# Tensor-engine issue order of the sparse-attention score matmuls in the job loop

A Trainium2 kernel in raw Bass, reviewed for correctness before it was run.

## The reference

~~~python
import jax, jax.numpy as jnp
from jax import lax
import numpy as np
D_MODEL = 1024
BATCH = 1
SEQ = 256
DEPTH = 2
N_A_LAYERS = DEPTH // 2
N_B_LAYERS = DEPTH - N_A_LAYERS
NSA_HEADS = 16
NSA_HEAD_DIM = D_MODEL // NSA_HEADS
NSA_KV_GROUPS = 2
NSA_HEADS_PER_GROUP = NSA_HEADS // NSA_KV_GROUPS
NSA_KV_WIDTH = NSA_KV_GROUPS * NSA_HEAD_DIM
NSA_GATE_WIDTH = 3 * NSA_HEADS
NSA_IN_WIDTH = D_MODEL + 6 * NSA_KV_WIDTH + NSA_GATE_WIDTH
CMP_BLOCK = 32
CMP_STRIDE = 16
CMP_MLP_HIDDEN = 128
SLC_BLOCK = 64
SLC_TOPK = 16
WINDOW = 512
NSA_Q_BLOCK = 64
FORCE_BONUS = 1000.0
DIFF_HEADS = 8
DIFF_HEAD_DIM = D_MODEL // (2 * DIFF_HEADS)
DIFF_V_DIM = 2 * DIFF_HEAD_DIM
DIFF_Q_BLOCK = 128
ROPE_THETA = 500000.0
ROPE_FRACTION = 4
D_FF = 2816
DEEPNORM_ALPHA = (2 * DEPTH) ** 0.25
DEEPNORM_BETA = (8 * DEPTH) ** -0.25
NORM_EPS = 1e-5
NEG = -1e30
kernel_name = 'yoco_nsa_diffattn_macaron_deepnorm'
def partial_rope(x, positions):
    d = x.shape[-1]
    r = d // ROPE_FRACTION
    half = r // 2
    inv = ROPE_THETA ** (-jnp.arange(half, dtype=jnp.float32) * 2.0 / r)
    ang = positions.astype(jnp.float32)[:, None] * inv[None, :]
    cos = jnp.cos(ang)[:, None, :].astype(x.dtype)
    sin = jnp.sin(ang)[:, None, :].astype(x.dtype)
    x1 = x[..., :half]
    x2 = x[..., half:r]
    return jnp.concatenate([x1 * cos - x2 * sin, x1 * sin + x2 * cos, x[..., r:]], axis=-1)
def layer_norm(x, g, b):
    xf = x.astype(jnp.float32)
    mu = jnp.mean(xf, axis=-1, keepdims=True)
    var = jnp.mean(jnp.square(xf - mu), axis=-1, keepdims=True)
    return ((xf - mu) * lax.rsqrt(var + NORM_EPS) * g + b).astype(x.dtype)
def rms_norm(x, g):
    xf = x.astype(jnp.float32)
    return (xf * lax.rsqrt(jnp.mean(jnp.square(xf), axis=-1, keepdims=True) + NORM_EPS) * g).astype(x.dtype)
def post_norm(x, f, g, b):
    return layer_norm(DEEPNORM_ALPHA * x + f, g, b)
def swiglu(x, w_gate, w_up, w_down):
    return (jax.nn.silu(x @ w_gate) * (x @ w_up)) @ w_down
def compress(k, pos_emb, w1, b1, w2):
    B, S, G, Dh = k.shape
    n_c = (S - CMP_BLOCK) // CMP_STRIDE + 1
    idx = np.arange(n_c)[:, None] * CMP_STRIDE + np.arange(CMP_BLOCK)[None, :]
    blocks = k[:, idx] + pos_emb[:, None, :]
    blocks = jnp.swapaxes(blocks, 2, 3).reshape(B, n_c, G, CMP_BLOCK * Dh)
    return jax.nn.gelu(blocks @ w1 + b1) @ w2
def cmp_to_slc_matrix(n_c, n_sel):
    c0 = np.arange(n_c)[:, None] * CMP_STRIDE
    s0 = np.arange(n_sel)[None, :] * SLC_BLOCK
    ov = np.minimum(c0 + CMP_BLOCK, s0 + SLC_BLOCK) - np.maximum(c0, s0)
    return (np.clip(ov, 0, None) / CMP_BLOCK).astype(np.float32)
def nsa_mixer(x, w_in, pos_k, w1_k, b1_k, w2_k, pos_v, w1_v, b1_v, w2_v, w_out, positions):
    B, S, _ = x.shape
    H, G, Hg, Dh = NSA_HEADS, NSA_KV_GROUPS, NSA_HEADS_PER_GROUP, NSA_HEAD_DIM
    QB = NSA_Q_BLOCK
    proj = x @ w_in
    cuts = [int(c) for c in np.cumsum([D_MODEL] + [NSA_KV_WIDTH] * 6)]
    q, kc, vc, ks, vs, kw, vw, gates = jnp.split(proj, cuts, axis=-1)
    q = q.reshape(B, S, H, Dh) * (Dh ** -0.5)
    q_rot = partial_rope(q, positions)
    kv = lambda t: t.reshape(B, S, G, Dh)
    k_cmp = compress(kv(kc), pos_k, w1_k, b1_k, w2_k)
    v_cmp = compress(kv(vc), pos_v, w1_v, b1_v, w2_v)
    n_c = k_cmp.shape[1]
    n_sel = S // SLC_BLOCK
    k_blocks = partial_rope(kv(ks), positions).reshape(B, n_sel, SLC_BLOCK, G, Dh).transpose(0, 3, 1, 2, 4)
    v_blocks = kv(vs).reshape(B, n_sel, SLC_BLOCK, G, Dh).transpose(0, 3, 1, 2, 4)
    pad = ((0, 0), (WINDOW, 0), (0, 0), (0, 0))
    kw_pad = jnp.pad(partial_rope(kv(kw), positions), pad)
    vw_pad = jnp.pad(kv(vw), pad)
    cmp_end = jnp.asarray(np.arange(n_c) * CMP_STRIDE + CMP_BLOCK - 1)
    overlap = jnp.asarray(cmp_to_slc_matrix(n_c, n_sel))
    k_top = min(SLC_TOPK, n_sel)
    nqb = S // QB
    bi = jnp.arange(B)[:, None, None, None]
    gi = jnp.arange(G)[None, None, :, None]
    blk = jnp.arange(n_sel)
    def to_blocks(t):
        return jnp.moveaxis(t.reshape(B, nqb, QB, G, Hg, Dh), 1, 0)
    def step(args):
        qc, qr, i = args
        t = i * QB + jnp.arange(QB)
        vis = cmp_end[None, :] <= t[:, None]
        s = jnp.einsum('bqghd,bcgd->bqghc', qc, k_cmp).astype(jnp.float32)
        s = jnp.where(vis[None, :, None, None, :], s, NEG)
        p_cmp = jax.nn.softmax(s, axis=-1) * jnp.any(vis, axis=-1)[None, :, None, None, None]
        o_cmp = jnp.einsum('bqghc,bcgd->bqghd', p_cmp.astype(v_cmp.dtype), v_cmp)
        cur = t // SLC_BLOCK
        imp = jnp.einsum('bqghc,cn->bqgn', p_cmp, overlap)
        forced = (blk[None] == 0) | (blk[None] == cur[:, None]) | (blk[None] == cur[:, None] - 1)
        valid = blk[None] <= cur[:, None]
        imp = jnp.where(valid[None, :, None, :], imp + jnp.where(forced, FORCE_BONUS, 0.0)[None, :, None, :], NEG)
        _, sel = lax.top_k(imp, k_top)
        k_sel = k_blocks[bi, gi, sel]
        v_sel = v_blocks[bi, gi, sel]
        key_pos = sel[..., None] * SLC_BLOCK + jnp.arange(SLC_BLOCK)
        ok = key_pos <= t[None, :, None, None, None]
        s = jnp.einsum('bqghd,bqgnkd->bqghnk', qr, k_sel).astype(jnp.float32)
        s = jnp.where(ok[:, :, :, None], s, NEG)
        p = jax.nn.softmax(s.reshape(s.shape[:4] + (-1,)), axis=-1).reshape(s.shape)
        o_slc = jnp.einsum('bqghnk,bqgnkd->bqghd', p.astype(v_sel.dtype), v_sel)
        start = i * QB
        k_win = lax.dynamic_slice_in_dim(kw_pad, start, QB + WINDOW, axis=1)
        v_win = lax.dynamic_slice_in_dim(vw_pad, start, QB + WINDOW, axis=1)
        kpos = start - WINDOW + jnp.arange(QB + WINDOW)
        okw = (kpos[None] <= t[:, None]) & (kpos[None] > t[:, None] - WINDOW) & (kpos[None] >= 0)
        s = jnp.einsum('bqghd,bkgd->bqghk', qr, k_win).astype(jnp.float32)
        s = jnp.where(okw[None, :, None, None, :], s, NEG)
        p = jax.nn.softmax(s, axis=-1)
        o_win = jnp.einsum('bqghk,bkgd->bqghd', p.astype(v_win.dtype), v_win)
        return o_cmp, o_slc, o_win
    outs = lax.map(step, (to_blocks(q), to_blocks(q_rot), jnp.arange(nqb)))
    o_cmp, o_slc, o_win = [jnp.moveaxis(o, 0, 1).reshape(B, S, H, Dh) for o in outs]
    g = jax.nn.sigmoid(gates.reshape(B, S, 3, H))[..., None]
    o = g[:, :, 0] * o_cmp + g[:, :, 1] * o_slc + g[:, :, 2] * o_win
    return o.reshape(B, S, D_MODEL) @ w_out
def shared_kv(x, w_kv, positions):
    B, S, _ = x.shape
    k, v = jnp.split(x @ w_kv, [D_MODEL], axis=-1)
    k = k.reshape(B, S, 2, DIFF_HEADS, DIFF_HEAD_DIM)
    k1 = partial_rope(k[:, :, 0], positions)
    k2 = partial_rope(k[:, :, 1], positions)
    return k1, k2, v.reshape(B, S, DIFF_HEADS, DIFF_V_DIM)
def diff_mixer(x, k1, k2, v, w_q, lq1, lk1, lq2, lk2, subln_g, w_out, positions, lambda_init):
    B, S, _ = x.shape
    H, Dh, QB = DIFF_HEADS, DIFF_HEAD_DIM, DIFF_Q_BLOCK
    q = (x @ w_q).reshape(B, S, 2, H, Dh) * (Dh ** -0.5)
    q1 = partial_rope(q[:, :, 0], positions)
    q2 = partial_rope(q[:, :, 1], positions)
    lam = (jnp.exp(jnp.sum(lq1.astype(jnp.float32) * lk1.astype(jnp.float32)))
           - jnp.exp(jnp.sum(lq2.astype(jnp.float32) * lk2.astype(jnp.float32))) + lambda_init)
    nqb = S // QB
    to_blocks = lambda t: jnp.moveaxis(t.reshape(B, nqb, QB, H, Dh), 1, 0)
    kpos = jnp.arange(S)
    def step(args):
        q1b, q2b, i = args
        t = i * QB + jnp.arange(QB)
        mask = (kpos[None, :] <= t[:, None])[None, None]
        def attn_map(qb, k):
            s = jnp.einsum('bqhd,bkhd->bhqk', qb, k).astype(jnp.float32)
            return jax.nn.softmax(jnp.where(mask, s, NEG), axis=-1)
        a = attn_map(q1b, k1) - lam * attn_map(q2b, k2)
        return jnp.einsum('bhqk,bkhe->bqhe', a.astype(v.dtype), v)
    o = lax.map(step, (to_blocks(q1), to_blocks(q2), jnp.arange(nqb)))
    o = jnp.moveaxis(o, 0, 1).reshape(B, S, H, DIFF_V_DIM)
    o = rms_norm(o, subln_g) * (1.0 - lambda_init)
    return o.reshape(B, S, D_MODEL) @ w_out
def setup_inputs(seed: int = 0) -> dict:
    key = jax.random.key(seed)
    ks = jax.random.split(key, 32)
    f32 = jnp.float32
    nrm = lambda k, shape, scale: jax.random.normal(k, shape, f32) * scale
    D, F, Dh = D_MODEL, D_FF, NSA_HEAD_DIM
    L_flat = CMP_BLOCK * Dh
    return {
        'x': nrm(ks[0], (BATCH, SEQ, D), 1.0),
        'ffn1_w_gate': nrm(ks[1], (DEPTH, D, F), D ** -0.5),
        'ffn1_w_up': nrm(ks[2], (DEPTH, D, F), D ** -0.5),
        'ffn1_w_down': nrm(ks[3], (DEPTH, F, D), F ** -0.5 * DEEPNORM_BETA),
        'ffn2_w_gate': nrm(ks[4], (DEPTH, D, F), D ** -0.5),
        'ffn2_w_up': nrm(ks[5], (DEPTH, D, F), D ** -0.5),
        'ffn2_w_down': nrm(ks[6], (DEPTH, F, D), F ** -0.5 * DEEPNORM_BETA),
        'ln_g': 1.0 + nrm(ks[7], (DEPTH, 3, D), 0.02),
        'ln_b': nrm(ks[8], (DEPTH, 3, D), 0.02),
        'a_w_in': nrm(ks[9], (N_A_LAYERS, D, NSA_IN_WIDTH), D ** -0.5),
        'a_cmp_pos_k': nrm(ks[10], (N_A_LAYERS, CMP_BLOCK, Dh), 0.02),
        'a_cmp_w1_k': nrm(ks[11], (N_A_LAYERS, L_flat, CMP_MLP_HIDDEN), L_flat ** -0.5),
        'a_cmp_b1_k': nrm(ks[12], (N_A_LAYERS, CMP_MLP_HIDDEN), 0.02),
        'a_cmp_w2_k': nrm(ks[13], (N_A_LAYERS, CMP_MLP_HIDDEN, Dh), CMP_MLP_HIDDEN ** -0.5),
        'a_cmp_pos_v': nrm(ks[14], (N_A_LAYERS, CMP_BLOCK, Dh), 0.02),
        'a_cmp_w1_v': nrm(ks[15], (N_A_LAYERS, L_flat, CMP_MLP_HIDDEN), L_flat ** -0.5),
        'a_cmp_b1_v': nrm(ks[16], (N_A_LAYERS, CMP_MLP_HIDDEN), 0.02),
        'a_cmp_w2_v': nrm(ks[17], (N_A_LAYERS, CMP_MLP_HIDDEN, Dh), CMP_MLP_HIDDEN ** -0.5),
        'a_w_out': nrm(ks[18], (N_A_LAYERS, D, D), D ** -0.5 * DEEPNORM_BETA),
        'b_w_kv_shared': nrm(ks[19], (D, 2 * D), D ** -0.5),
        'b_w_q': nrm(ks[20], (N_B_LAYERS, D, D), D ** -0.5),
        'b_lambda_q1': nrm(ks[21], (N_B_LAYERS, DIFF_HEAD_DIM), 0.1),
        'b_lambda_k1': nrm(ks[22], (N_B_LAYERS, DIFF_HEAD_DIM), 0.1),
        'b_lambda_q2': nrm(ks[23], (N_B_LAYERS, DIFF_HEAD_DIM), 0.1),
        'b_lambda_k2': nrm(ks[24], (N_B_LAYERS, DIFF_HEAD_DIM), 0.1),
        'b_subln_g': 1.0 + nrm(ks[25], (N_B_LAYERS, DIFF_V_DIM), 0.02),
        'b_w_out': nrm(ks[26], (N_B_LAYERS, D, D), D ** -0.5 * DEEPNORM_BETA),
    }
def reference(x, ffn1_w_gate, ffn1_w_up, ffn1_w_down, ffn2_w_gate, ffn2_w_up, ffn2_w_down,
              ln_g, ln_b, a_w_in, a_cmp_pos_k, a_cmp_w1_k, a_cmp_b1_k, a_cmp_w2_k,
              a_cmp_pos_v, a_cmp_w1_v, a_cmp_b1_v, a_cmp_w2_v, a_w_out,
              b_w_kv_shared, b_w_q, b_lambda_q1, b_lambda_k1, b_lambda_q2, b_lambda_k2,
              b_subln_g, b_w_out):
    S = x.shape[1]
    positions = jnp.arange(S)
    k1 = k2 = v = None
    for layer in range(DEPTH):
        x = post_norm(x, 0.5 * swiglu(x, ffn1_w_gate[layer], ffn1_w_up[layer], ffn1_w_down[layer]),
                      ln_g[layer, 0], ln_b[layer, 0])
        if layer < N_A_LAYERS:
            mix = nsa_mixer(x, a_w_in[layer], a_cmp_pos_k[layer], a_cmp_w1_k[layer], a_cmp_b1_k[layer],
                            a_cmp_w2_k[layer], a_cmp_pos_v[layer], a_cmp_w1_v[layer], a_cmp_b1_v[layer],
                            a_cmp_w2_v[layer], a_w_out[layer], positions)
        else:
            j = layer - N_A_LAYERS
            lambda_init = 0.8 - 0.6 * float(np.exp(-0.3 * layer))
            mix = diff_mixer(x, k1, k2, v, b_w_q[j], b_lambda_q1[j], b_lambda_k1[j], b_lambda_q2[j],
                             b_lambda_k2[j], b_subln_g[j], b_w_out[j], positions, lambda_init)
        x = post_norm(x, mix, ln_g[layer, 1], ln_b[layer, 1])
        x = post_norm(x, 0.5 * swiglu(x, ffn2_w_gate[layer], ffn2_w_up[layer], ffn2_w_down[layer]),
                      ln_g[layer, 2], ln_b[layer, 2])
        if layer == N_A_LAYERS - 1:
            k1, k2, v = shared_kv(x, b_w_kv_shared, positions)
    return x
_drawn_inputs = setup_inputs
def setup_inputs(seed=0):
    import zlib
    import numpy as np
    out = dict(_drawn_inputs(seed))
    spreads = {}
    factors = {'a_cmp_pos_k': 23.298,
     'a_cmp_w1_k': 2.775,
     'a_cmp_b1_k': 64.0,
     'a_cmp_w2_k': 2.895,
     'a_cmp_pos_v': 8.0,
     'a_cmp_b1_v': 8.0,
     'b_lambda_q1': 8.0,
     'b_lambda_k1': 8.0,
     'b_subln_g': 27.523}
    for name, (base, spread) in spreads.items():
        noise = np.random.default_rng([zlib.crc32(name.encode()), seed]).standard_normal(out[name].shape)
        drawn = base * np.exp(spread * noise) if base else spread * noise
        out[name] = __import__('jax').numpy.asarray(drawn.astype(out[name].dtype))
    for name, factor in factors.items():
        out[name] = (out[name] * factor).astype(out[name].dtype)
    return out
~~~

## The kernel before

This version passed the check below.

Parts that the change does not touch are left out, as marked.

~~~python
from contextlib import ExitStack
import concourse.bass as bass
from concourse import mybir
F32 = mybir.dt.float32
F32R = mybir.dt.float32r
BF16 = mybir.dt.bfloat16
ALU = mybir.AluOpType
ACT = mybir.ActivationFunctionType
AX = mybir.AxisListType
P = 128
SEQ, D, FF, DEPTH = 256, 1024, 2816, 2
TOKS = SEQ // P
KT = D // P
FT = FF // P
NSA_HEADS, NSA_GROUPS, DH = 16, 2, 64
CMP_BLOCK, CMP_STRIDE, HID = 32, 16, 128
N_CMP = (SEQ - CMP_BLOCK) // CMP_STRIDE + 1
SLC_BLOCK, SLC_TOPK, WINDOW = 64, 16, 512
DIFF_HEADS, DIFF_V = 8, 128
ROT = DH // 4
KV_COLS = 6 * NSA_GROUPS * DH + 3 * NSA_HEADS
ALPHA = (2 * DEPTH) ** 0.25
EPS = 1e-5
NEG = -1e30
LAMBDA_INIT = 0.8 - 0.6 * 0.7408182206817179
assert SEQ // SLC_BLOCK <= SLC_TOPK and SEQ <= WINDOW
assert TOKS == 2 and KT == 8
C_COS, C_SIN, C_CMP, C_ANY, C_HEAD, C_COLS = 0, 32, 64, 96, 98, 106
KC, VC, KS, VS, KW, VW, GT = 0, 128, 256, 384, 512, 640, 768
SLOTS = 4
UNIT = 2048
G_FULL = FF // 512
HALF = FF - 512 * G_FULL
UNITS_GU = 4 * G_FULL + 2
UNITS_DOWN = FT // 2
UNITS_FFN = UNITS_GU + UNITS_DOWN
DOWN_GROUPS = [[0, 1, 2], [3, 4, 5, 6], [7, 8, 9, 10]]
assert HALF == 256 and DOWN_GROUPS[-1][-1] == UNITS_DOWN - 1
STAGES = ["ffn0", "nsa_in", "nsa_out", "ffn1", "kv", "ffn2", "diff_q", "diff_out", "ffn3"]
STAGE_UNITS = {"nsa_in": 8, "nsa_out": 4, "kv": 8, "diff_q": 4, "diff_out": 4}
STAGE_UNITS.update({f"ffn{i}": UNITS_FFN for i in range(4)})
NORM_OF = {"ffn0": 0, "nsa_out": 1, "ffn1": 2, "ffn2": 3, "diff_out": 4, "ffn3": 5}
# ... lines 43 to 52 left out
NSA_JOBS, NSA_TURNS = attention_jobs(NSA_HEADS // 2)
DIFF_JOBS, DIFF_TURNS = attention_jobs(DIFF_HEADS // 2)
TILE0_DONE = {"nsa": (14, 15), "diff": (7, 9)}
DIFF_NORM_STEP = {0: 6, 1: 8, 2: 12}
OUT_LOW_STEPS = {8: (0,), 9: (1, 2), 10: (3,), 11: (4, 5), 12: (6,), 13: (7,)}
DIFF_OUT_STEPS = {9: (0,), 10: (1,), 11: (2,), 12: (3,), 13: (4,)}
PCT_STEPS = (3, 7)
COMPRESSED_SHARE_STEPS = (2, 13)
SECOND_COMPRESSED = {2: range(0, 3), 3: range(3, 6), 4: range(6, 8)}
LATE_PARTS = {"nsa": {6: (0,), 9: (1,), 11: (2,), 13: (3,)}}
DIFF_EARLY = [("kr", tok, part) for tok in range(TOKS) for part in range(4)] + [("ks", 0, 0), ("ks", 0, 1), ("qr", 0, 0),
                                                                               ("qr", 0, 1)]
DIFF_LATE = {0: ((("ks", 0, 2), ("qr", 0, 2)), (("ks", 0, 3), ("qr", 0, 3))), 1: ((("ks", 1, 0),), (("ks", 1, 1),)),
             2: ((("qr", 1, 0),), (("qr", 1, 1),)), 3: ((("ks", 1, 2),), ()), 4: ((), (("ks", 1, 3),)),
             6: ((("qr", 1, 2),), (("qr", 1, 3),))}
DIFF_QUERY_STEPS = {0: (4, 5), 1: (6,), 2: (7,)}
# ... lines 69 to 73 left out
def ends_turn(jobs, j, turn):
    return j >= 0 and jobs[j][3] and jobs[j][0] == turn
def ends_turn_at(jobs, j):
    return j >= 0 and jobs[j][3]
def jobs_through(jobs, turn):
    return sum(job[0] <= turn for job in jobs)
def count_events():
# ... lines 81 to 96 left out
    for stage in STAGES:
        if stage.startswith("ffn"):
            pair("h", stage)
        if stage == "nsa_in":
# ... lines 101 to 103 left out
            four("qr", "nsa", 0)
            for i, _, tr, pv in job_steps(NSA_JOBS):
                if i == 0:
                    pair("q", 1)
# ... lines 108 to 116 left out
        if stage == "diff_q":
            turn.extend([(name, "diff", tok, part) for name, tok, part in DIFF_EARLY])
            for i, _, tr, pv in job_steps(DIFF_JOBS):
                first, second = DIFF_LATE.get(i, ((), ()))
                turn.extend([(name, "diff", tok, part) for name, tok, part in first])
# ... lines 122 to 132 left out
UNIT_OF, FILL_OF, TURN_OF, SPLIT_OF = count_events()
# ... lines 134 to 140 left out
N_UNITS = UNIT_OF["ffn3"] + UNITS_FFN
SUMS_FFN = 2 * (G_FULL - 1) + 1
# ... lines 143 to 152 left out
def build_program(nc, x_in, x_turned, const, squares_in, w_gate_up, w_downs, ln_g, ln_b, w_in, w_out_a,
                  cmp_pos, cmp_w1, cmp_b1, cmp_w2, w_kv, w_q, lambdas, subln_g, w_out_b, out):
    with ExitStack() as ctx:
        def sb(name, shape, dt=F32, scope=ctx):
            return scope.enter_context(nc.sbuf_tensor(name, shape, dt))
        def sem(name):
            return ctx.enter_context(nc.semaphore(name))
# ... lines 160 to 240 left out
        acc = ctx.enter_context(nc.psum_tensor("acc", [P, 4, 512], F32))
        trb = ctx.enter_context(nc.psum_tensor("trb", [P, 2, 512], F32))
        aux = ctx.enter_context(nc.psum_tensor("aux", [P, 2, 512], F32))
# ... lines 244 to 334 left out
        def _(sp):
            def load_x(tok):
                sp.dma_start(x[:, tok, :], x_in[tok * P:(tok + 1) * P, :]).then_inc(x_landed[tok], 16)
            def load(n, src, freed=None):
                if freed is not None:
                    sp.wait_ge(lo_ready, freed)
                elif n >= SLOTS:
# ... lines 342 to 407 left out
        def _(pool):
# ... lines 409 to 419 left out
            def load_norm(k):
                if k:
                    pool.wait_ge(x_ready, 2 * k)
                if k in (1, 4):
                    kind, jobs = ("nsa", NSA_JOBS) if k == 1 else ("diff", DIFF_JOBS)
                    pool.wait_ge(tr_full, TURN_OF["p", kind, len(jobs) - 1] + 1)
                for j, w in enumerate((ln_g, ln_b)):
# ... lines 427 to 526 left out
        def _(act):
            def split_unit(n, slot, in_count, used):
                act.wait_ge(raw_in[slot], in_count)
                if used is not None:
                    act.wait_ge(unit_used, used)
                k, c = unit_shape(n)
# ... lines 533 to 702 left out
            compressed_exp(0)
            for i, sc, tr, pv in job_steps(NSA_JOBS):
                if tr:
                    copy_p("nsa", i - 2)
                for part in LATE_PARTS["nsa"].get(i, ()):
                    copy_heads(("qr", "nsa"), 1, part, nqs)
                if sc:
                    exps("nsa", NSA_JOBS, i, 0)
                if i == 5:
                    compressed_exp(1)
# ... lines 713 to 747 left out
            split_parts(n0 + 5, range(4))
            for i, sc, tr, pv in job_steps(DIFF_JOBS):
                for name, tok, part in DIFF_LATE.get(i, ((), ()))[0]:
                    copy_keys_or_queries(name, tok, part)
                if sc:
                    exps("diff", DIFF_JOBS, i, len(NSA_JOBS))
                if tr:
                    copy_joined(i - 2)
# ... lines 756 to 761 left out
                if i in range(8, 12):
                    split_parts(n0 + 7, (i - 8,))
                if pv >= 0 and DIFF_JOBS[pv][3]:
                    squares_of(DIFF_JOBS[pv][0])
            x_high("diff_o", 1)
            act.wait_ge(out_hi, 14)
# ... lines 768 to 776 left out
        def _(dve):
# ... lines 778 to 817 left out
            def norm(stage, tok, meanwhile=None):
# ... lines 819 to 831 left out
                link(dve.scalar_tensor_tensor(x[:, tok, :], y[:, tok, :], total[:, tok, 1:2], norm_gb[:, 0, :],
                                              ALU.subtract, ALU.mult))
                if meanwhile is not None:
                    meanwhile()
                dve.wait_ge(rstd_ready, 2 * k + tok + 1)
# ... lines 837 to 1064 left out
            def nsa_mix(turn):
                tok, g = NSA_TURNS[turn]
                h0 = g * 8
                heads = slice(h0, h0 + 8)
                dve.wait_ge(exp_done, jobs_through(NSA_JOBS, turn))
                link(dve.reciprocal(share[:, :, 0:8], sums[:, tok, :, heads]))
                link(dve.tensor_tensor(share[:, :, 0:8], share[:, :, 0:8],
# ... lines 1072 to 1085 left out
            compressed_shift(0)
            for i, sc, tr, pv in job_steps(NSA_JOBS):
                if sc:
                    maxima(NSA_JOBS, i, 0, score_bank[i % 3])
                if i in PCT_STEPS:
                    copy_compressed(PCT_STEPS.index(i))
                if pv >= 1 and NSA_JOBS[pv - 1][3]:
                    nsa_add(NSA_JOBS[pv - 1][0])
                if i == 0:
                    copy_queries(1)
# ... lines 1096 to 1099 left out
                if i == 5:
                    compressed_shift(1)
                if pv >= 0 and NSA_JOBS[pv][3]:
                    nsa_mix(NSA_JOBS[pv][0])
                if i in TILE0_DONE["nsa"]:
                    x_low("nsa_o", 0, [TILE0_DONE["nsa"].index(i)])
# ... lines 1106 to 1168 left out
            def join_maps(i):
                _, tok, heads, _ = DIFF_JOBS[i]
                width = P * (tok + 1)
                hs = slice(heads[0], heads[-1] + 1)
                dve.wait_ge(exp_done, len(NSA_JOBS) + i + 1)
                link(dve.reciprocal(share[:, 1, hs], sums[:, tok, 1, hs]))
                link(dve.scalar_tensor_tensor(share[:, 0, hs], sums[:, tok, 0, hs], lam[:, 3:4], share[:, 1, hs],
# ... lines 1176 to 1188 left out
            def diff_norm(turn):
# ... lines 1190 to 1192 left out
                dve.tensor_tensor(to.rearrange("p (k d) -> p k d", d=DIFF_V), o.rearrange("p (k d) -> p k d", d=DIFF_V),
                                  bc(rms[:, 2, turn, :].unsqueeze(2), P, 4, DIFF_V), ALU.mult).then_inc(turn_mixed, 1)
            for i, sc, tr, pv in job_steps(DIFF_JOBS):
                if sc:
                    maxima(DIFF_JOBS, i, len(NSA_JOBS), diff_bank[i])
                if i - 1 in TILE0_DONE["diff"]:
                    x_low("diff_o", 0, [TILE0_DONE["diff"].index(i - 1)])
# ... lines 1200 to 1207 left out
                for turn in range(len(DIFF_TURNS) - 1):
                    if i == DIFF_NORM_STEP[turn]:
                        diff_norm(turn)
                if ends_turn_at(DIFF_JOBS, pv - 1):
                    diff_sums(DIFF_JOBS[pv - 1][0])
                for q in OUT_LOW_STEPS.get(i, ()):
                    split_parts(n0 + 6 + q // 4, (q % 4,))
# ... lines 1215 to 1220 left out
        def _(pe):
# ... lines 1222 to 1258 left out
            def turn_blocks(t, bank, blocks, wait):
                if wait is not None:
                    pe.wait_ge(tr_free[bank], wait)
                for j, b in enumerate(blocks):
# ... lines 1263 to 1282 left out
            def group(tok, e, n0, js, emit, between=None, operand=None, inner=None):
                open_acc(e)
                between = dict(between or {})
                if operand is not None:
                    copied(*operand, 0)
                    second = 1 if emit is columns_unit else 2
# ... lines 1289 to 1291 left out
            def wide_unit(n, half, banks, second_banks=None):
                hi, lo = weights(w_hi, n), weights(w_lo, n)
                for b, bank in enumerate(banks):
                    if b == 2 and second_banks is not None:
                        second_banks()
                    cols = slice(b * P, (b + 1) * P)
# ... lines 1298 to 1323 left out
            def ffn_stage(stage, turn_rest, operand, next_x):
# ... lines 1325 to 1360 left out
                for i, js in enumerate(DOWN_GROUPS):
# ... lines 1362 to 1367 left out
                    if stage == "ffn3" and i == len(DOWN_GROUPS) - 1:
                        for half in range(2):
                            for j in js:
# ... lines 1371 to 1373 left out
                                    ins = emit(n0 + UNITS_GU + j, j, 1, [half])
                                if half:
                                    ins.then_inc(unit_used, 1)
                            if not half:
                                ins.then_inc(half_full, 1)
                        continue
                    ins = run_units(1, n0 + UNITS_GU, js, emit, between={
                        2: lambda: turn_x(stage, 0)} if next_x and i == len(DOWN_GROUPS) - 1 else None)
                    if i == len(DOWN_GROUPS) - 1:
                        finish(1, ins)
            def last_quarters(n, j):
                hi, lo = weights(w_hi, n), weights(w_lo, n)
                for quarter, bank in enumerate((acc[:, 3, 0:256], aux[:, 0, 0:256])):
                    cols = slice(512 + quarter * 256, 768 + quarter * 256)
                    if quarter:
                        pe.wait_ge(stats_ready, 2 * NORM_OF["ffn3"] + 1)
                    for k in range(2):
                        kt = 2 * j + k
                        ins = three(bank, ht_hi[:, kt, P:2 * P], ht_lo[:, kt, P:2 * P], hi[:, k, cols], lo[:, k, cols],
                                    quarter == 1 and k == 0, k == 1)
                    if quarter == 0:
                        ins.then_inc(half_full, 1)
                return ins
            def nsa_out_stage():
                n0, e = UNIT_OF["nsa_out"], FILL_OF["nsa_out", 0, 0]
                emit = rows_unit(xt_hi, xt_lo, KT)
                def turn_o():
                    pe.wait_ge(turn_mixed, len(NSA_TURNS))
                    turn_wide(("x", "nsa_o", 1), nq[:, 1, :])
                pe.wait_ge(exp_done, len(NSA_JOBS))
                group(0, e, n0, range(4), emit, {3: turn_o}, ("x", "nsa_o", 0))
                group(1, e + 1, n0, range(4), emit, {2: lambda: turn_x("nsa_out", 0)}, ("x", "nsa_o", 1))
            def scores(jobs, i, bank, q_t, key_t):
                _, tok, heads, _ = jobs[i]
                width = P * (tok + 1)
                k = 0
                for h in heads:
                    for m in range(2):
                        for part in range(2):
                            pe.matmul(bank[:, k * width:(k + 1) * width], q_t(h, m)[:, tok * P:(tok + 1) * P],
                                      key_t(h, m, part)[:, 0:width], start=(part == 0), stop=False)
                        ins = pe.matmul(bank[:, (k + 1) * width - P:(k + 1) * width], id_bf[:], diag_bf[:],
                                        start=False, stop=True)
                        k += 1
                ins.then_inc(score_full, 1)
            def turn_p(kind, i, base):
                pe.wait_ge(exp_done, base + i + 1)
                turn(("p", kind, i), [probs[:, i % 3, j * P:(j + 1) * P] for j in range(4)])
            def values(kind, jobs, j, v_of, width, first, per_turn):
                turn_no, tok, heads, last = jobs[j]
                if j == 3 or ends_turn_at(jobs, j - 1):
                    first(turn_no)
                copied("p", kind, j)
                k = 0
                for h in heads:
                    for m in range(2):
                        for kb in range(tok + 1):
                            ins = pe.matmul(acc[:, 2 + m, (h % per_turn) * width:(h % per_turn + 1) * width],
                                            turned_probs[:, j % 2, k * P:(k + 1) * P], v_of(h, m, kb), start=(kb == 0),
                                            stop=(kb == tok))
                            k += 1
                if last:
                    ins.then_inc(turn_full, 1)
            def warm_up(n):
                for _ in range(n):
                    pe.matmul(aux[:, 0, 0:P], diag_bf[:], diag_bf[:], start=True, stop=True)
            pe.wait_ge(warm_ready, 1)
            warm_up(40)
            ffn_stage("ffn0", lambda: None, ("x", "start"), True)
            n0 = UNIT_OF["nsa_in"]
            def turn_kc(b):
                pe.wait_ge(k_dup, 2)
                turn(("kc", b), [y[:, tok, b * 256 + g * P:b * 256 + (g + 1) * P] for g in range(NSA_GROUPS)
                                 for tok in range(TOKS)])
            def turn_kr(m):
                pe.wait_ge(beside_ready, 2)
                turn(("kr", m), [beside[tok][:, 2 * m + g].rearrange("p s d -> p (s d)").bitcast(F32)
                                 for g in range(NSA_GROUPS) for tok in range(TOKS)])
            def swap_halves(name, of, src):
                t = TURN_OF[name]
                copied(*of)
                pe.wait_ge(tr_free[t % 2], t // 2)
                pe.matmul(trb[:, t % 2], swap, src, start=True, stop=True).then_inc(tr_full, 1)
            def hidden(b, k, of):
                if k == 0:
                    copied("kc", b)
                    pe.wait_ge(w1_in, 32)
                w = w1k if b == 0 else w1v[:]
                pairs = CMP_BLOCK // 2
                for pair in range(k * pairs // of, (k + 1) * pairs // of):
                    ins = pe.matmul(aux[:, b, 0:2 * N_CMP], w[:, pair, :], blk[:, b, pair, :], start=(pair == 0),
                                    stop=(pair == pairs - 1))
                if k == of - 1:
                    ins.then_inc(hid_full, 1)
            def second_layer():
                pe.wait_ge(hid_ready, 1)
                pe.matmul(aux[:, 0, 64:64 + 2 * N_CMP], w2k2[:].rearrange("p r d -> p (r d)"), hid[:, 0, :],
                          start=True, stop=True).then_inc(cmp_full, 1)
                pe.wait_ge(cmp_ready, 1)
                for g in range(NSA_GROUPS):
                    ins = pe.matmul(aux[:, 1, 64 + g * DH:64 + (g + 1) * DH],
                                    hid_rep[:, g].rearrange("p h c -> p (h c)"), w2_sb[:, 1, :], start=True, stop=True)
                ins.then_inc(cmp_full, 1)
            def turn_q(tok):
                pe.wait_ge(acc_free, FILL_OF["nsa_in", 1, tok] + 1)
                turn_wide(("q", tok), nq[:, tok, :])
            def turn_heads(name, tok, part, k):
                pe.wait_ge(beside_ready, k + 1)
                turn((*name, tok, part), [beside[k][:, 4 * part + j].rearrange("p s d -> p (s d)").bitcast(F32)
                                          for j in range(4)])
            def compressed_scores(tok, pairs=range(NSA_HEADS // 2)):
                if pairs[0] == 0:
                    for part in range(2):
                        copied("q", tok, part)
                    if tok == 0:
                        pe.wait_ge(cmp_ready, 3)
                for pair in pairs:
                    ins = pe.matmul(aux[:, tok, pair * 32:(pair + 1) * 32], nqt[:, pair, tok * P:(tok + 1) * P],
                                    kcb[:, pair // 4].rearrange("p r c -> p (r c)"), start=True, stop=True)
                if pairs[-1] == NSA_HEADS // 2 - 1:
                    ins.then_inc(cs_full, 1)
            e = FILL_OF["nsa_in", 0, 0]
            group(0, e, n0, range(4), columns_unit, None, ("x", "ffn0", 0), {3: {2: lambda: turn_x("ffn0", 1)}})
            group(1, e + 1, n0, range(4), columns_unit, None, ("x", "ffn0", 1))
            group(0, e + 2, n0 + 4, range(4), columns_unit, {2: lambda: turn_kc(0), 3: lambda: turn_kc(1)},
                  inner={3: {k: lambda k=k: hidden(0, k, 4) for k in range(4)}})
            group(1, e + 3, n0 + 4, range(4), columns_unit,
                  {1: lambda: turn_q(0), 2: lambda: (turn_kr(0), turn_kr(1)),
                   3: lambda: (second_layer(), *(swap_halves(("ks", m), ("kr", m),
                                                             nks[:, 0, m].rearrange("p g t -> p (g t)"))
                                                 for m in range(2)))},
                  inner={j: {k: lambda j=j, k=k: hidden(1, 4 * j + k, 8) for k in range(4)} for j in range(2)})
            compressed_scores(0)
            for part in range(4):
                turn_heads(("qr", "nsa"), 0, part, 2)
            def nsa_first(turn_no):
                tok, g = NSA_TURNS[turn_no]
                if turn_no:
                    pe.wait_ge(cmp_read, turn_no)
                else:
                    pe.wait_ge(cs_copied, 2)
                if g == 0:
                    copied("pc", tok)
                pe.matmul(aux[:, 1], pct[:, 2 * tok + g, :], vcb[:, g].rearrange("p h d -> p (h d)"), start=True,
                          stop=True).then_inc(cmp_out, 1)
                if turn_no:
                    pe.wait_ge(turn_read, turn_no)
            pe.wait_ge(masks_ready, 2)
            pe.wait_ge(acc_free, e + 3)
            def nsa_scores(i):
                if i < 8 and i % 2 == 0:
                    copied("qr", "nsa", 0, i // 2)
                if 8 <= i < 24 and i % 4 == 0:
                    copied("qr", "nsa", 1, i // 4 - 2)
                if i >= 3:
                    pe.wait_ge(exp_done, i - 2)
                both_maps(i)
            def masks(maps):
                return diag_bf[:].unsqueeze(1).broadcast_to([P, maps, P])
            def both_maps(i):
                _, tok, heads, _ = NSA_JOBS[i]
                bank = score_bank[i % 3]
                if tok == 0:
                    pe.matmul(bank.rearrange("p (m c) -> p m c", c=P), id_bf[:], masks(4), start=True, stop=False)
                for k, h in enumerate(heads):
                    both = bank[:, 2 * k * P:2 * (k + 1) * P] if tok == 0 else bank
                    both = both.rearrange("p (m c) -> p m c", m=2)
                    for part in range(2):
                        ins = pe.matmul(both, nqs[:, h, tok * P:(tok + 1) * P],
                                        nks[:, part, :, h // 8, 0:P * (tok + 1)], start=(tok == 1 and part == 0),
                                        stop=(tok == 0 and part == 1 and h == heads[-1]))
                if tok == 1:
                    ins = pe.matmul(both[:, :, P:2 * P], id_bf[:], masks(2), start=False, stop=True)
                ins.then_inc(score_full, 1)
            for i, sc, tr, pv in job_steps(NSA_JOBS):
                if i == 0:
                    for m in range(2):
                        copied("ks", m)
                if i == 2:
                    pe.wait_ge(cs_copied, 1)
                if sc and not ends_turn_at(NSA_JOBS, pv - 2):
                    nsa_scores(i)
                if i == 0:
                    turn_q(1)
                if i in SECOND_COMPRESSED:
                    compressed_scores(1, SECOND_COMPRESSED[i])
                if tr:
                    turn_p("nsa", i - 2, 0)
                if i in PCT_STEPS:
                    tok = PCT_STEPS.index(i)
                    pe.wait_ge(cexp_done, tok + 1)
                    turn(("pc", tok), [cs[:, tok, 8 * g:8 * g + 8].rearrange("p h c -> p (h c)") for g in range(NSA_GROUPS)])
                for part in LATE_PARTS["nsa"].get(i, ()):
                    turn_heads(("qr", "nsa"), 1, part, 3)
                if ends_turn_at(NSA_JOBS, pv - 1) and i + 1 < len(NSA_JOBS):
                    nsa_scores(i + 1)
                if pv >= 0:
                    values("nsa", NSA_JOBS, pv,
                           lambda h, m, kb: kv_a[:, kb, (VS, VW)[m] + (h // 8) * DH:(VS, VW)[m] + (h // 8 + 1) * DH],
                           DH, nsa_first, 8)
                if i in TILE0_DONE["nsa"]:
                    half = TILE0_DONE["nsa"].index(i)
                    pe.wait_ge(turn_mixed, half + 1)
                    turn_wide(("x", "nsa_o", 0), nq[:, 0, :], [half])
            nsa_out_stage()
            ffn_stage("ffn1", lambda: turn_x("nsa_out", 1), ("x", "nsa_out"), True)
            n0, e = UNIT_OF["kv"], FILL_OF["kv", 0, 0]
            group(0, e, n0, range(4), columns_unit, None, ("x", "ffn1", 0), {3: {2: lambda: turn_x("ffn1", 1)}})
            group(1, e + 1, n0, range(4), columns_unit, None, ("x", "ffn1", 1))
            group(0, e + 2, n0 + 4, range(4), columns_unit)
            group(1, e + 3, n0 + 4, range(4), columns_unit)
            ffn_stage("ffn2", lambda: None, ("x", "ffn1"), True)
            n0, e = UNIT_OF["diff_q"], FILL_OF["diff_q", 0, 0]
            def diff_turn(name, tok, part):
                if name == "ks":
                    swap_halves(("ks", "diff", tok, part), ("kr", "diff", tok, part),
                                dks[:, 0, 4 * part:4 * part + 4, tok * P:(tok + 1) * P])
                else:
                    k, at = (4 + tok, part) if name == "kr" else (6 + 2 * tok + part // 2, part % 2)
                    pe.wait_ge(beside_ready, k + 1)
                    turn((name, "diff", tok, part), [beside[k][:, 4 * at + j].rearrange("p s d -> p (s d)").bitcast(F32)
                                                     for j in range(4)])
            def query_piece(kt):
                n = n0 + 2 + kt // 4
                ins = three(acc[:, 3], xt_hi[:, kt, P:2 * P], xt_lo[:, kt, P:2 * P], weights(w_hi, n)[:, kt % 4],
                            weights(w_lo, n)[:, kt % 4], kt == 0, kt == KT - 1)
                if kt % 4 == 3:
                    ins.then_inc(unit_used, 1)
            early = [lambda t=t: diff_turn(*t) for t in DIFF_EARLY]
            open_acc(e)
            copied("x", "ffn2", 0, 0)
            run_units(0, n0, (0,), columns_unit)
            copied("x", "ffn2", 0, 1)
            run_units(0, n0, (1,), columns_unit).then_inc(half_query_full, 1)
            finish(0, run_units(0, n0, (2, 3), columns_unit, inner={1: {2: lambda: turn_x("ffn2", 1)}}))
            open_acc(e + 1)
            copied("x", "ffn2", 1, 0)
            run_units(1, n0, (0,), columns_unit, inner={0: {1: early[0], 3: early[1]}})
            copied("x", "ffn2", 1, 1)
            run_units(1, n0, (1,), columns_unit, inner={0: {k: early[2 + k] for k in range(4)}})
            query_piece(0)
            early[6]()
            early[7]()
            query_piece(1)
            early[8]()
            early[9]()
            early[10]()
            query_piece(2)
            early[11]()
            query_piece(3)
            def diff_values(j):
                turn_no, tok, heads, last = DIFF_JOBS[j]
                if j == 0:
                    pe.wait_ge(half_query_out, 2)
                elif DIFF_JOBS[j - 1][3] and turn_no == 1:
                    pe.wait_ge(acc_free, e + 2)
                elif DIFF_JOBS[j - 1][3]:
                    pe.wait_ge(turn_mixed, len(NSA_TURNS) + turn_no - 1)
                copied("p", "diff", j)
                k = 0
                for h in heads:
                    for kb in range(tok + 1):
                        ins = pe.matmul(acc[:, 2 + turn_no % 2, (h % 4) * DIFF_V:(h % 4 + 1) * DIFF_V],
                                        turned_probs[:, j % 2, k * P:(k + 1) * P],
                                        v_b[:, kb, h * DIFF_V:(h + 1) * DIFF_V], start=(kb == 0), stop=(kb == tok))
                        k += 1
                if last:
                    ins.then_inc(turn_full, 1)
            def diff_out_piece(kt):
                n = UNIT_OF["diff_out"] + kt // 2
                if kt == 0:
                    pe.wait_ge(exp_done, len(NSA_JOBS) + 6)
                if kt % 4 == 0:
                    copied("x", "diff_o", 0, kt // 4)
                pe.wait_ge(lo_ready, n + 1)
                for c in range(2):
                    cols = slice(c * 512, (c + 1) * 512)
                    ins = three(acc[:, c], xt_hi[:, kt, 0:P], xt_lo[:, kt, 0:P], weights(w_hi, n)[:, kt % 2, cols],
                                weights(w_lo, n)[:, kt % 2, cols], kt == 0, kt == KT - 1)
                if kt == KT - 1:
                    finish(0, ins)
            for i, sc, tr, pv in job_steps(DIFF_JOBS):
                if i in (0, 2, 4, 8):
                    tok, half = i // 4 > 0, int(i in (2, 8))
                    for m in range(2):
                        copied("qr", "diff", int(tok), 2 * half + m)
                        for t in range(tok + 1):
                            copied("ks", "diff", t, 2 * half + m)
                if i == 0:
                    pe.wait_ge(acc_free, e + 1)
                if sc:
                    if i >= 8:
                        pe.wait_ge(exp_done, len(NSA_JOBS) + i - 1)
                    elif i >= 4:
                        pe.wait_ge(exp_done, len(NSA_JOBS) + i - 3)
                    scores(DIFF_JOBS, i, diff_bank[i], lambda h, m: dqs[:, map_slot(h, m)],
                           lambda h, m, part: dks[:, part, map_slot(h, m)])
                for t in DIFF_LATE.get(i, ((), ()))[0]:
                    diff_turn(*t)
                for kt in DIFF_QUERY_STEPS.get(i, ()):
                    query_piece(kt)
                for kt in DIFF_OUT_STEPS.get(i, ()):
                    diff_out_piece(kt)
                if tr:
                    pe.wait_ge(maps_joined, i - 1)
                    _, tok, heads, _ = DIFF_JOBS[i - 2]
                    turn(("p", "diff", i - 2), [probs[:, (i - 2) % 3, j * P:(j + 1) * P]
                                                for j in ((0, 1) if tok else (0, 2))])
                for t in DIFF_LATE.get(i, ((), ()))[1]:
                    diff_turn(*t)
                if pv >= 0:
                    diff_values(pv)
                if i in TILE0_DONE["diff"]:
                    half = TILE0_DONE["diff"].index(i)
                    pe.wait_ge(turn_mixed, len(NSA_TURNS) + half + 1)
                    turn_wide(("x", "diff_o", 0), dq[:, 0, :], [half])
            for kt in (5, 6):
                diff_out_piece(kt)
            pe.wait_ge(turn_mixed, len(NSA_TURNS) + len(DIFF_TURNS))
            turn_wide(("x", "diff_o", 1), dq[:, 1, :])
            diff_out_piece(7)
            group(1, FILL_OF["diff_out", 0, 1], UNIT_OF["diff_out"], range(4), rows_unit(xt_hi, xt_lo, KT),
                  {2: lambda: turn_x("diff_out", 0)}, ("x", "diff_o", 1))
            ffn_stage("ffn3", lambda: turn_x("diff_out", 1), ("x", "diff_out"), False)
def constants():
    import numpy as np
    c = np.zeros((P, C_COLS), np.float32)
    q = np.arange(P)
    squares = np.concatenate([np.eye(P), np.where(q[None, :] <= q[:, None], 0.0, NEG)], 1).astype(np.float32)
    half = ROT // 2
    inv = np.float32(500000.0) ** (-np.arange(half, dtype=np.float32) * np.float32(2.0) / np.float32(ROT))
    ang = np.arange(SEQ, dtype=np.float32)[:, None] * inv[None, :].astype(np.float32)
    for tok in range(TOKS):
        a = np.tile(ang[tok * P:(tok + 1) * P], (1, 2))
        c[:, C_COS + tok * ROT:C_COS + (tok + 1) * ROT] = np.cos(a)
        c[:, C_SIN + tok * ROT:C_SIN + (tok + 1) * ROT] = np.sin(a)
        end = np.arange(16) * CMP_STRIDE + CMP_BLOCK - 1
        sees = (end[None, :] <= (q + tok * P)[:, None]) & (np.arange(16) < N_CMP)[None, :]
        c[:, C_CMP + tok * 16:C_CMP + (tok + 1) * 16] = np.where(sees, 0.0, NEG)
        c[:, C_ANY + tok] = sees.any(1)
    c[:, C_HEAD:C_HEAD + 8] = (q[:, None] // 16) == np.arange(8)[None, :]
    return c, squares
def kernel(**inputs):
    import numpy as np
    import concourse.bacc as bacc
    from concourse.bass_utils import run_bass_kernel_spmd as run
    nc = bacc.Bacc("TRN2", target_bir_lowering=False, num_devices=1)
    arrays = {}
    def dram(name, a):
        a = np.ascontiguousarray(a)
        arrays[name] = a
        return nc.dram_tensor(name, a.shape, mybir.dt.from_np(a.dtype), kind="ExternalInput").ap()
    a = {k: np.asarray(v) for k, v in inputs.items()}
    def ffn(which):
        return [dram(f"ffn{b}_{which}_{layer}", a[f"ffn{b}_{which}"][layer]) for layer in range(DEPTH) for b in (1, 2)]
    def gate_up():
        full = 512 * G_FULL
        return [dram(f"ffn{b}_gate_up_{layer}", np.concatenate(
            [a[f"ffn{b}_w_{which}"][layer][:, cols] for cols in (slice(0, full), slice(full, FF))
             for which in ("gate", "up")], axis=1)) for layer in range(DEPTH) for b in (1, 2)]
    def by_half(w):
        return w.reshape(D, 2, 2, 4, DH).transpose(0, 2, 1, 3, 4).reshape(D, D)
    def two(name):
        return [a[f"a_cmp_{name}_k"][0], a[f"a_cmp_{name}_v"][0]]
    args = [
        dram("x_in", a["x"][0]),
        dram("x_turned", a["x"][0].T),
        dram("const", constants()[0]),
        dram("squares", constants()[1]),
        gate_up(), ffn("w_down"),
        dram("norm_gain", a["ln_g"].reshape(3 * DEPTH, D)),
        dram("norm_bias", a["ln_b"].reshape(3 * DEPTH, D)),
        dram("w_in", a["a_w_in"][0]),
        dram("w_out_a", a["a_w_out"][0]),
        dram("cmp_pos", np.stack([p.reshape(CMP_BLOCK // 2, 2 * DH).T for p in two("pos")])),
        dram("cmp_w1", np.stack(two("w1"))),
# ... lines 1750 to 1756 left out
        nc.dram_tensor("out", (SEQ, D), F32, kind="ExternalOutput").ap(),
# ... lines 1758 to 1762 left out
~~~

## The change

The tensor engine's loop over the sparse-attention jobs now issues its score matmuls in pairs. Job 0 goes alone at step 0, and every odd step issues the jobs numbered `i` and `i + 1`. The vector and scalar engines then always have a second score bank to work on while the tensor engine does transposes and value products. This regular rule replaces the old one, which brought a score job forward only around the end of a turn.

~~~diff
--- before.py
+++ after.py
@@ -1550,11 +1550,14 @@
                     for m in range(2):
                         copied("ks", m)
                 if i == 2:
                     pe.wait_ge(cs_copied, 1)
-                if sc and not ends_turn_at(NSA_JOBS, pv - 2):
+                if sc and i % 2 == 1:
                     nsa_scores(i)
+                    if i + 1 < len(NSA_JOBS):
+                        nsa_scores(i + 1)
                 if i == 0:
+                    nsa_scores(0)
                     turn_q(1)
                 if i in SECOND_COMPRESSED:
                     compressed_scores(1, SECOND_COMPRESSED[i])
                 if tr:
@@ -1564,10 +1567,8 @@
                     pe.wait_ge(cexp_done, tok + 1)
                     turn(("pc", tok), [cs[:, tok, 8 * g:8 * g + 8].rearrange("p h c -> p (h c)") for g in range(NSA_GROUPS)])
                 for part in LATE_PARTS["nsa"].get(i, ()):
                     turn_heads(("qr", "nsa"), 1, part, 3)
-                if ends_turn_at(NSA_JOBS, pv - 1) and i + 1 < len(NSA_JOBS):
-                    nsa_scores(i + 1)
                 if pv >= 0:
                     values("nsa", NSA_JOBS, pv,
                            lambda h, m, kb: kv_a[:, kb, (VS, VW)[m] + (h // 8) * DH:(VS, VW)[m] + (h // 8 + 1) * DH],
                            DH, nsa_first, 8)
~~~

## The check

The check is the build for the chip, then a run in the instruction-level simulator with its race detector on. The run must end, and the outputs must be finite and agree with the reference within bounds. The ways it can end:

A. it passes
B. a data race: two accesses to the same memory (SBUF, PSUM or DRAM) that nothing orders, a PSUM bank conflict among them
C. a semaphore race: a wait that different increments can meet, or an increment or clear that is not ordered with a wait and can change what the wait sees
D. deadlock or hang: instructions wait on each other for ever, whether the build finds the cycle, the simulator stops, or the run times out
E. NaN or inf turns up in an output or on the way
F. wrong values: finite, but they differ from the reference by more than the check allows
G. a read of memory that was never written or still holds another tile's data, or an access out of bounds
H. the build refuses the kernel: no space, an operand or instruction that the hardware rules do not allow, or a check of the builder such as low-precision accumulation
I. the chip stops the program with an error

## The review, before the run

**Coverage and counts.** The limits in `nsa_scores` (`8 <= i < 24`) and the tile split imply 24 jobs: eight for tile 0 and sixteen for tile 1. The new order is 0, then (1,2), (3,4) up to (21,22), then 23. The guard `i + 1 < len(NSA_JOBS)` stops job 24. Each job is issued once and in ascending order, so `score_full` still reaches `i + 1` for job `i`. Safe.

**Score bank reuse from job 3 on.** `score_bank[i % 3]` is guarded inside `nsa_scores` by `pe.wait_ge(exp_done, i - 2)`. That wait moves with the call. At step 3, job 4 waits for `exp_done` of 2, which means job 1's exponentials have left the same bank. Safe.

**Deadlock.** At odd step `i`, job `i + 1` needs `exp_done >= i - 1`. `turn_p("nsa", i - 2, 0)` needs the same value later in that step. The scalar engine's `exps` for job `i - 2` follows `copy_p` of job `i - 4`, whose transpose was issued at tensor step `i - 2`. No cycle appears.

**Query copies.** Job 8, now at step 7, waits for `copied("qr", "nsa", 1, 0)`, whose transpose is at step 6. Jobs 12, 16 and 20 run at steps 11, 15 and 19, and their transposes are at steps 9, 11 and 13. Tile 0's four parts are transposed before the loop. Safe.

**Transposes and probabilities.** The order of turns is unchanged, so `TURN_OF` still matches. `copy_p` still waits for the transpose before `exps` rewrites a `probs` slot. `values` and transposes keep their relative order, so `turned_probs[:, j % 2]` stays protected.

**End of turn.** `nsa_first` may wait on vector work that follows `maxima` of the same step. The scores for that step are issued at that step's start or one step earlier, so the vector engine can get there.

**First use of score bank 2.** This place deserves the least trust. PSUM holds `acc` (4 banks), `trb` (2) and `aux` (2). During this loop `values` owns `acc[:, 2]` and `acc[:, 3]`, transposes own `trb`, and `nsa_first` and `compressed_scores(1, …)` own `aux[:, 1]`. The three score banks can only be `acc[:, 0]`, `acc[:, 1]` and `aux[:, 0]`.

`compressed_scores(0)` writes `aux[:, 0, pair * 32:(pair + 1) * 32]` before the loop. Those 256 columns are then read out into `cs`, most likely by the vector engine's `compressed_shift(0)`. The tensor engine learns of that read through `if i == 2: pe.wait_ge(cs_copied, 1)`. Its placement just before job 2's scores implies `score_bank[2]` is `aux[:, 0]`.

After the change, `nsa_scores(2)` runs at step 1, while that wait still runs at step 2. Job 2 is below 3, so it has no `exp_done` wait. Its first instruction is the 512-column mask matmul with `start=True`, which overwrites the whole bank.

Other waits that might order it:
- `masks_ready` and `acc_free` up to `e + 3` concern other data.
- `turn_q(1)` waits for the query fill to be drained and for `trb` to be free. The drain should precede `compressed_shift(0)`, which stands directly before the vector loop.
- `copied("qr", "nsa", 0, 1)` waits for a copy that should precede `compressed_exp(0)` on the scalar engine. That copy does not show that `aux[:, 0]` has been read.

So the write and the read of `aux[:, 0]` appear unordered. The Trainium skill's PSUM page says that hardware does not arbitrate such an overlap within a bank and quadrant. A detector that follows orderings should report this before any numbers are compared. One escape is a hidden line that copies the compressed scores out ahead of the tile 0 query copies on the same engine, which would make the old wait redundant.

**Shapes, dtypes, numerics.** No operand changes. If the overwrite does land first, the compressed branch would hold finite wrong values or mask values.

Chances: A 0.14, B 0.75, C 0.01, D 0.03, E 0.01, F 0.04, G 0.01, H 0.005, I 0.005.

Forecast: B

## The result

The version failed with a data race.

~~~text
PsumBankConflict: PSUM bank conflict (core 0): PE WRITE(aux) and the earlier DVE READ(aux) both use PSUM bank 6, partitions 0-31, and nothing orders them: the earlier instruction is DVE instruction #156 and engine PE is only synchronized with DVE instructions through #155. Two engines may not access one 2048-byte PSUM bank within the same 32-partition quadrant at the same time, reads included and whether or not their bytes overlap (here partitions 0-127 on DVE and 0-127 on PE): the bank is one single-ported RAM per partition and the hardware does not arbitrate. On trn2 the NEFF runs to completion and NRT reports TRAINIUM_NC_ERROR_TYPE_PSUM_COLLISION (NRT_EXEC_COMPLETED_WITH_ERR, code 1004), a colliding read can return corrupted data and a colliding Activation or DVE write is mostly dropped; measured for every pairing of a PE write, an Activation read or write and a DVE read or write in one block, clean across quadrants and across banks. Order the two with a semaphore wait, or put them on different banks. (neuron-cc's scheduler fences such pairs, in a pass concourse does not run; Tile serializes the accesses to each PSUM bank.)
Prior Instruction I-2033 : DVE TensorTensor wait:S[cs_full]>=1 out=[dt.float32@cs_set:[[512, 128], [1, 256]]] in=[dt.float32@aux_set:[[1024, 128], [1, 256]], dt.float32@cst_set+64:[[106, 128], [0, 16], [1, 16]]] op=AluOpType.add  update:S[cs_copied]++1
Current Instruction I-4000 :  PE Matmult wait:S[tr_free1]>=8 out=[dt.float32@aux_set:[[1024, 128], [1, 512]]] in=[dt.bfloat16@diag_bf_set:[[128, 128], [0, 4], [1, 128]], dt.bfloat16@id_bf_set:[[128, 128], [1, 128]]] start_tensor_calc=True stop_tensor_calc=False tile_size=(128, 128) tile_position=(0, 0) 
~~~

## The repair

A later version passed the same check. Against the failing version:

~~~diff
--- before.py
+++ after.py
@@ -1543,19 +1543,19 @@
                                         nks[:, part, :, h // 8, 0:P * (tok + 1)], start=(tok == 1 and part == 0),
                                         stop=(tok == 0 and part == 1 and h == heads[-1]))
                 if tok == 1:
                     ins = pe.matmul(both[:, :, P:2 * P], id_bf[:], masks(2), start=False, stop=True)
                 ins.then_inc(score_full, 1)
             for i, sc, tr, pv in job_steps(NSA_JOBS):
                 if i == 0:
                     for m in range(2):
                         copied("ks", m)
-                if i == 2:
+                if i == 1:
                     pe.wait_ge(cs_copied, 1)
                 if sc and i % 2 == 1:
                     nsa_scores(i)
                     if i + 1 < len(NSA_JOBS):
                         nsa_scores(i + 1)
                 if i == 0:
                     nsa_scores(0)
                     turn_q(1)
                 if i in SECOND_COMPRESSED:
~~~

## Why

**The fault.** The change brings the score matmuls of job 2 forward by one step and leaves the wait that protected their PSUM bank where it was. Before the change, step 2 ran these lines in this order:

`if i == 2:`
`pe.wait_ge(cs_copied, 1)`
`if sc and not ends_turn_at(NSA_JOBS, pv - 2):`
`nsa_scores(i)`

After the change, the odd-step rule `if sc and i % 2 == 1:` fires at `i == 1`. It calls `nsa_scores(i)` for job 1 and then `nsa_scores(i + 1)` for job 2. The wait is still reached only at `i == 2`, after job 2 has been issued.

**Which job and which bank.** The allocations are `acc` with four banks, `trb` with two and `aux` with two, so PSUM bank 6 is `aux[:, 0]`. The PE instruction in the message writes 512 columns of `aux`, with `diag_bf` repeated four times as one operand, `id_bf` as the other, and `start_tensor_calc=True`. That is the mask matmul `pe.matmul(bank.rearrange("p (m c) -> p m c", c=P), id_bf[:], masks(4), start=True, stop=False)`, issued once for each tile 0 job.

Jobs 0 and 1 ran ahead of the wait in the version that passed, so their banks are not bank 6. Job 5 also uses `score_bank[2]`, but it is issued at step 5, after the wait. Job 2, issued at step 1, is the one left.

**The other side.** `compressed_scores(0)` fills 256 columns of `aux[:, 0]` before the loop. The DVE instruction in the message waits for `cs_full`, adds a table to those columns, writes `cs` and increments `cs_copied`. That increment is what the wait in the loop exists to see.

**Why nothing else orders the two.** `if i >= 3:` exempts job 2 from the `exp_done` wait. The PE instruction carries `wait:S[tr_free1]>=8`, a transpose-bank semaphore. The call just before it in `nsa_scores(2)` is `copied("qr", "nsa", 0, i // 2)`, so this wait very likely comes from there. All of PE's waits together reach DVE instruction #155. The read is #156, one instruction beyond.

**The repair.** One line changes: `if i == 2:` becomes `if i == 1:`. PE now waits for `cs_copied` of 1 at the start of step 1, before it issues job 1 or job 2. This cures the fault, because the awaited increment is attached to the very instruction that reads the bank. The mask matmul cannot start until that read has completed.

The wait does not hang the loop. The message shows the incrementing instruction waiting for `cs_full` of 1, which `compressed_scores(0)` provides before the loop. The repaired version passed the check.

The paired issue order stays as the change wrote it, and the guard `if i + 1 < len(NSA_JOBS):` has no part in the fault. The repair also holds back job 1, which does not use bank 6. Placing the wait between the two calls at step 1 would not hold back job 1; that is not run.

**Not settled.** The definitions of `copied`, `score_bank` and `compressed_shift` are left out, so DVE instruction #155 cannot be named. The message states that order is missing. It does not show that the two accesses overlapped in time, and it calls the DVE read the earlier one. Whether any output was wrong in the failing run is not shown.

## On a chip

It can do harm on a chip: the Trainium skill's PSUM page says that a PE write meeting a VectorE access in one bank and quadrant is not arbitrated, ends with status 1004 and mostly gives the reader wrong data. By the code, if the mask matmul finished before the read began, the compressed scores would be overwritten with no collision at all. How often either would happen depends on timing, which nothing above shows.

## The review in hindsight

The review was right on letter, cause and place. The deciding step was: "After the change, `nsa_scores(2)` runs at step 1, while that wait still runs at step 2." It got there by counting PSUM banks until three were left for the scores, `aux[:, 0]` among them. From the place of `pe.wait_ge(cs_copied, 1)` just before job 2's scores it then took `score_bank[2]` to be `aux[:, 0]`.

It also tested several other waits that could have supplied the order, and noted that `if i >= 3:` exempts job 2. The message agrees: PE was synchronized with DVE only up to the instruction before the read. The chance left for a hidden ordering line was fair, because the bodies of `copied` and `compressed_shift` are left out. No real flaw shows.

## What to carry to other kernels

When work is issued earlier in a software-pipelined loop, list every wait that stood between its old and its new place, and move each one that protects a buffer the work touches, after checking that it can be met at the new place. A wait keyed to a step number, such as `if i == 2:`, does not follow the call it was written for. Look hardest at the first use of each rotating bank: the steady-state wait often exempts it, and a special wait may be all that orders it after the bank's previous owner.
